# A change to a kernel

A Trainium2 kernel in Tile. Each change is traced through the code before it is run; then its result is given, and at the end why.

## The inputs

From the reference program:

~~~python
D_MODEL = 1024
BATCH = 1
SEQ = 512
DEPTH = 2
HEAD_DIM = 64
A_GROUPS = ((128, 1), (512, 4), (2048, 16))
A_HEADS_PER_GROUP = 4
A_HEADS = A_HEADS_PER_GROUP * len(A_GROUPS)
A_WIDTH = A_HEADS * HEAD_DIM
B_HEADS = D_MODEL // HEAD_DIM
B_WIDTH = B_HEADS * HEAD_DIM
N_A = DEPTH // 2
N_B = DEPTH - N_A
D_FF = 2816
CONV_W = 3
ROPE_DIM = HEAD_DIM // 4
ROPE_THETA = 500000.0
BLK = 128
EPS = 1e-6
NEG = -1e30
kernel_name = "yoco_dilated_fox_convffn_trunk"
_drawn_inputs = setup_inputs
def setup_inputs(seed: int = 0) -> dict:
    key = jax.random.key(seed)
    ks = jax.random.split(key, 14)
    def nrm(k, shape, fan_in):
        return jax.random.normal(k, shape, jnp.float32) * fan_in ** -0.5
    return {
        "x": jax.random.normal(ks[0], (BATCH, SEQ, D_MODEL), jnp.float32),
        "norm_gains": 1.0 + 0.05 * jax.random.normal(ks[1], (DEPTH, 4, D_MODEL), jnp.float32),
        "w_qkv_a": nrm(ks[2], (N_A, D_MODEL, 3 * A_WIDTH), D_MODEL),
        "w_o_a": nrm(ks[3], (N_A, A_WIDTH, D_MODEL), A_WIDTH),
        "w_q_b": nrm(ks[4], (N_B, D_MODEL, B_WIDTH), D_MODEL),
        "w_o_b": nrm(ks[5], (N_B, B_WIDTH, D_MODEL), B_WIDTH),
        "kv_norm": 1.0 + 0.05 * jax.random.normal(ks[6], (D_MODEL,), jnp.float32),
        "w_kvf": nrm(ks[7], (D_MODEL, 2 * B_WIDTH + B_HEADS), D_MODEL),
        "b_f": 3.0 + 0.5 * jax.random.normal(ks[8], (B_HEADS,), jnp.float32),
        "w_up": nrm(ks[9], (DEPTH, D_MODEL, 2 * D_FF), D_MODEL),
        "conv_w": nrm(ks[10], (DEPTH, CONV_W, 2 * D_FF), CONV_W),
        "conv_b": 0.01 * jax.random.normal(ks[11], (DEPTH, 2 * D_FF), jnp.float32),
        "w_down": nrm(ks[12], (DEPTH, D_FF, D_MODEL), D_FF),
    }
def setup_inputs(seed=0):
    import zlib
    import numpy as np
    out = dict(_drawn_inputs(seed))
    spreads = {}
    factors = {'conv_b': 4.734}
    for name, (base, spread) in spreads.items():
        noise = np.random.default_rng([zlib.crc32(name.encode()), seed]).standard_normal(out[name].shape)
        drawn = base * np.exp(spread * noise) if base else spread * noise
        out[name] = __import__('jax').numpy.asarray(drawn.astype(out[name].dtype))
    for name, factor in factors.items():
        out[name] = (out[name] * factor).astype(out[name].dtype)
    return out
~~~

## The kernel

This version passes the check below. Parts that the changes do not touch are left out, as marked.

~~~python
import itertools
from contextlib import ExitStack
import concourse.bass as bass
import concourse.tile as tile
from concourse import mybir
from concourse.masks import make_identity
from concourse._compat import with_exitstack
F32 = mybir.dt.float32
F32R = mybir.dt.float32r
BF16 = mybir.dt.bfloat16
AF = mybir.ActivationFunctionType
ALU = mybir.AluOpType
D = 1024
T = 512
NB = 4
KD = D // 128
HD = 64
DFF = 2816
NF = DFF // 128
# ... lines 20 to 26 stand in the diff
LAST = 3
FILL = 26
class Weights:
    def __init__(self, nc, new_raw, new_pair, pieces):
        self.nc, self.new_raw, self.new_pair, self.pieces = nc, new_raw, new_pair, pieces
        self.ahead, self.ahead_dma = 4, 2
        self.raw, self.ready, self.half_done = {}, {}, []
        self.kept, self.added = {}, set()
        self.n_dma = self.n_split = self.n_get = 0
    def load(self, n):
        while self.n_dma < min(n, len(self.pieces)):
            raw = self.new_raw(self.n_dma)
            for dst, src in self.pieces[self.n_dma](raw):
                self.nc.sync.dma_start(dst, src)
            self.raw[self.n_dma] = raw
            self.n_dma += 1
    def high(self, minus=False):
        if self.n_split < len(self.pieces):
            self.load(self.n_split + 1 + self.ahead_dma)
            raw, pair = self.raw.pop(self.n_split), self.new_pair()
            for s in HALVES[self.n_split < 2]:
                self.nc.scalar.copy(pair[:, 0, s], raw[:, s])
            if minus:
                self.nc.scalar.activation(pair[:, 1], raw, AF.Copy, scale=-1.0)
            self.half_done.append((raw, pair))
    def low(self):
        if self.half_done:
            raw, pair = self.half_done.pop()
            for s in HALVES[self.n_split < 2]:
                self.nc.vector.tensor_tensor(pair[:, 1, s], raw[:, s], pair[:, 0, s].bitcast(F32), ALU.subtract)
            if self.n_split in self.kept:
                self.kept[self.n_split] = raw
            self.ready[self.n_split] = (pair[:, 0], pair[:, 1])
            self.n_split += 1
    def take(self, k):
        self.load(self.n_split + k + self.ahead_dma)
        raws = [self.raw.pop(self.n_split + i) for i in range(k)]
        self.n_split += k
        return raws
    def low_added(self):
        if self.half_done:
            raw, pair = self.half_done.pop()
# ... lines 69 to 71 left out
    def high_added(self):
        self.high(True)
        self.low_added()
    def split(self, n):
        while self.n_split < min(n, len(self.pieces)):
            if self.n_split in self.added:
                self.high_added()
                continue
            self.high()
            self.low()
    def get(self):
        self.n_get += 1
        self.split(self.n_get + self.ahead - 1)
        return self.ready.pop(self.n_get - 1)
@with_exitstack
def trunk_kernel(ctx, tc, x, norm_gains, w_qkv_a, w_o_a, w_q_b, w_o_b, kv_norm, w_kvf, b_f,
                 w_up, conv_w, conv_b, w_down, rope, out):
    nc = tc.nc
    act, dve, pool, pe, sp = nc.scalar, nc.vector, nc.gpsimd, nc.tensor, nc.sync
# ... lines 91 to 96 left out
    def t8(shape, dt=F32, name="t8"):
        return p8.tile(shape, dt, tag="t8", name=name)
    def t4(shape, dt=F32, name="t4"):
        return p4.tile(shape, dt, tag="t4", name=name)
# ... lines 101 to 139 left out
    dT = [tc.dram_tile([ND, 128, 2048], F32, name=f"dT{l}") for l in range(2)]
    def add_ffn(l):
        starts.append(len(pieces))
        for c in range(NF):
            if c in SEVEN:
# ... lines 145 to 149 left out
        for j in range(ND):
# ... lines 151 to 153 left out
        add_rows(w_down[l], range(1, NF, 2))
# ... lines 155 to 176 left out
    def new_raw(n):
        if n >= 6:
            return t4([128, 1024], name="wraw")
        if n % 2 == 0:
            early.append(t8([128, 2, 1024], name="wearly"))
        return early[-1][:, n % 2]
    W = Weights(nc, new_raw, lambda: t8([128, 2, 1024], F32R, name="w"), pieces)
    W.kept = {v0: None, v0 + 1: None}
    W.added = {n + i for n in starts for i in range(2 * SEVEN[0])}
    ctx.enter_context(tc.manual_schedule())
    h = cst.tile([128, NB, D], F32, name="h")
    H2 = (slice(0, 512), slice(512, 1024))
    def load_x(b, i):
        sp.dma_start(h[:, b, H2[i]], xv[b * 128:(b + 1) * 128, H2[i]])
    def load_gain(src, name):
        t = t4([128, D], name=name)
        sp.dma_start(t, bass.AP(tensor=src.tensor, offset=src.offset, ap=[[0, 128], [1, D]]))
# ... lines 194 to 204 left out
    sp.dma_start(g_rows, norm_gains[0, 0].rearrange("(k p) -> k p", p=128))
# ... lines 206 to 215 left out
    rp = t4([128, 8, 32], name="rope")
    sp.dma_start(rp, rope)
# ... lines 218 to 232 left out
    def mm3(o, ah, al, bh, bl, first, last, shared=False):
        pe.matmul(o, ah, bh, start=first, stop=False, skip_group_check=shared)
        pe.matmul(o, ah, bl, start=False, stop=False, skip_group_check=shared)
        pe.matmul(o, al, bh, start=False, stop=last, skip_group_check=shared)
    def rstd_h(b, r=None):
# ... lines 238 to 242 left out
        r = small(1, "rs") if r is None else r
        dve.reciprocal(r, sd)
        return r
    def normed(b, r, gain):
        xn = t4([128, D], name="xn")
        for s, g in zip(H2, gain):
            dve.scalar_tensor_tensor(xn[:, s], h[:, b, s], r, g, ALU.mult, ALU.mult)
        return xn
    def by_half(gain):
        return [gain[:, s] for s in H2]
    class Mix:
        def __init__(self, gain):
            self.gain, self.st = gain, {}
        def half(self, b, n, hf, o):
            self.part(b, n, o, H2[hf], n == 1)
        def part(self, b, n, o, s, last):
            if n == 0:
                self.st[b] = (small(2, "ss"), t4([128, D], name="mix"), small(1, "sd"), small(1, "vr"))
# ... lines 261 to 265 left out
            elif n == 0:
# ... lines 267 to 270 left out
        def add(self, b, parts=(slice(0, D),), done=None):
            _, m, sd, _ = self.st.pop(b)
            r = small(1, "rs")
            dve.reciprocal(r, sd)
            for s in parts:
                dve.scalar_tensor_tensor(h[:, b, s], m[:, s], r, h[:, b, s], ALU.mult, ALU.add)
                if done is not None:
                    done(s)
    def new_xT(name):
        hi = [t8([128, 4, T], F32R, name=f"{name}h{i}") for i in range(2)]
        lo = [t8([128, 4, T], F32R, name=f"{name}l{i}") for i in range(2)]
        return hi, lo
    def transpose_in(b, xn, xT):
        pts = []
        for i in range(2):
            pt = bank([128, 4, 128], name="xt_ps")
            pts.append(pt)
            for k in range(4):
                pe.transpose(pt[:, k, :], xn[:, (4 * i + k) * 128:(4 * i + k + 1) * 128], ident)
            s = slice(b * 128, b * 128 + 128)
            hi, lo = xT[0][i], xT[1][i]
            act.copy(hi[:, :, s], pt)
            dve.tensor_tensor(lo[:, :, s], pt, hi[:, :, s].bitcast(F32), ALU.subtract)
        return pts
    def xs(xT, kc, s):
        return xT[0][kc // 4][:, kc % 4, s], xT[1][kc // 4][:, kc % 4, s]
    def feat_mm(w, xT, o, s):
        wh, wl = (t.rearrange("p (k c) -> p k c", k=8) for t in w)
        for kc in range(KD):
            bh, bl = xs(xT, kc, s)
            mm3(o[:, s], wh[:, kc, :], wl[:, kc, :], bh, bl, kc == 0, kc == KD - 1)
    ALL, LO, HI = slice(0, 512), slice(0, 256), slice(256, 512)
    class Proj:
# ... lines 304 to 310 left out
        def step(self, kc, b, hf):
            ah, al = self.get_act(kc)
            w = self.weight(kc)
            s = slice(b * 128, b * 128 + 128)
            if kc == 0:
                self.banks[b, hf] = bank([128, 512], name="acc")
            mm3(self.banks[b, hf], ah[:, s], al[:, s], w[0][:, H2[hf]], w[1][:, H2[hf]], kc == 0, kc == self.KC - 1)
        def both(self, kc, b):
            if (kc, b) not in self.done:
                self.done.add((kc, b))
                for hf in range(2):
                    self.step(kc, b, hf)
        def finish(self, bd, ahead, hook=None):
            n = self.KC - self.R
            if hook is None:
# ... lines 326 to 332 left out
                    if b == 2:
                        hook()
                    for kc in range(n):
                        self.both(kc, b)
            for b in range(NB):
                for hf in range(2):
                    for i in range(self.R):
                        if b == 0 and hf == 0:
                            W.ahead = ahead + self.R - i
                        self.step(n + i, b, hf)
                    bd.half(b, hf, hf, self.banks[b, hf])
            W.ahead = 4
    class Boundary:
        order = (0, 1, 2, 3)
# ... lines 347 to 354 stand in the diff
            if n == 0:
                if i >= 2:
# ... lines 357 to 362 stand in the diff
            self.r[b] = rstd_h(b)
            self.xn[b] = normed(b, self.r[b], by_half(self.gain_next))
        def transpose(self, b):
# ... lines 366 to 373 stand in the diff
                return
            if b == 2:
                self.high = t8([128, 2, 4, 256], name="xsum")
            dve.tensor_tensor(self.high[:, 0, :, s], pts[0], self.low[:, 0, :, s], ALU.subtract)
            dve.tensor_tensor(self.high[:, 1, :, s], pts[1], self.high[:, 0, :, s], ALU.subtract)
        def sums(self):
            x, y = self.low, self.high
            dve.tensor_tensor(x[:, 0], x[:, 0], y[:, 1], ALU.subtract)
            dve.tensor_tensor(x[:, 1], x[:, 1], y[:, 1], ALU.subtract)
    class SharedBoundary(Boundary):
        order = (2, 3, 0, 1)
        def __init__(self, gain_mix, gains, name):
            super().__init__(gain_mix, None, name)
            self.gains = gains
        def half(self, i, n, hf, o):
            b = self.order[i]
            self.mix.half(b, n, hf, o)
            if (i, n) == (3, 0):
                self.transpose(self.order[1], lambda: self.norm(self.order[2]))
            elif n == 0 and i >= 1:
                self.norm(self.order[i - 1])
            if n == 1:
                self.mix.add(b)
            if (i, n) == (2, 1):
                self.transpose(self.order[0])
        def norm(self, b):
            self.r[b] = rstd_h(b)
            self.xn[b] = xn = t4([128, D], name="xn")
            dve.tensor_scalar(xn, h[:, b, :], self.r[b], None, ALU.mult)
        def transpose(self, b, later=None):
            if self.xT is None:
                self.xT = new_xT(self.name)
                self.nT = [t8([128, 4, T], name=f"nT{i}") for i in range(2)]
                self.kept = t8([128, 2, 2, 4, 128], name="xkept")
                self.xf = {}
            xn, s = self.xn.pop(b), slice(b * 128, b * 128 + 128)
            pts, xfs = [], []
            for i in range(2):
                pt = bank([128, 4, 128], name="xt_ps")
                for k in range(4):
                    pe.transpose(pt[:, k, :], xn[:, (4 * i + k) * 128:(4 * i + k + 1) * 128], ident)
                xf = self.kept[:, b - 2, i] if b >= 2 else t2([128, 4, 128], name="xf")
                dve.tensor_tensor(xf, pt, self.gains[:, 4 * i:4 * i + 4, None].to_broadcast([128, 4, 128]), ALU.mult)
                pts.append(pt)
                xfs.append(xf)
            for i, xf in enumerate(xfs):
                hi, lo = self.xT[0][i][:, :, s], self.xT[1][i][:, :, s]
                act.copy(hi, xf)
                dve.tensor_tensor(lo, xf, hi.bitcast(F32), ALU.subtract)
            if later is not None:
                later()
            for i, pt in enumerate(pts):
# ... lines 426 to 428 left out
        def sums(self, b):
# ... lines 430 to 438 left out
        def split_early(self, n):
            t = t8([128, 2, 4, 256], F32R, name="xs")
            for b in range(2):
                self.split_sum(t, self.xf[b][1 if n == 1 else 0], (slice(None), slice(None), slice(b * 128, b * 128 + 128)))
# ... lines 443 to 447 left out
        def split_late(self, i):
            t = t8([128, 2, 4, 256], F32R, name="xs")
# ... lines 450 to 454 left out
        def second(self, xT, kc):
            n, g = self.nT[kc // 4][:, kc % 4, :], self.gains[:, 8 + kc:9 + kc]
            hi, lo = xs(xT, kc, ALL)
            act.activation(hi, n, AF.Identity, scale=g)
            dve.scalar_tensor_tensor(lo, n, g, hi.bitcast(F32), ALU.mult, ALU.subtract)
    class Final:
        order = (2, 3, 0, 1)
# ... lines 462 to 464 left out
        def out(self, b):
            self.mix.add(b, H2, lambda s: sp.dma_start(outv[b * 128:(b + 1) * 128, s], h[:, b, s]))
        def half(self, i, n, hf, o):
            self.mix.half(self.order[i], n, hf, o)
            if n and i != 2:
                self.out(self.order[i])
        def part(self, b, n, o, s):
            self.mix.part(b, n, o, s, n == 2)
            if n != 1:
                self.out(b if n else self.order[2])
    def first_products(bd, n):
        bd.norm(3)
        outs = [bank([128, T], name="first") for _ in range(n)]
        ws = []
        for i, o in enumerate(outs):
            ws.append(W.get())
# ... lines 481 to 488 stand in the diff
    def load_conv(l):
        rows = t2([44, 4, 128], name="cv_rows")
        for j in range(3):
            sp.dma_start(rows[:, j, :], conv_w[l, j].rearrange("(c p) -> c p", p=128))
        sp.dma_start(rows[:, 3, :], conv_b[l].rearrange("(c p) -> c p", p=128))
        return rows
    def conv_columns(rows):
        pc = bank([128, 4, 44], name="cv_ps")
        for j in range(4):
            pe.transpose(pc[:, j, :], rows[:, j, :], ident[:44, :44])
        cp = sml.tile([128, 4, 44], F32, tag="conv", name="conv", bufs=2)
        dve.tensor_copy(cp, pc)
        return cp
    def down_sums(pairs, place, queue, lag, behind):
        live, n = [], len(pairs)
        for i in range(n + lag + behind):
            if i < n:
                l, j = pairs[i]
                a, b = place()
                live.append((a, b))
                r = w_down[l][j * 256:j * 256 + 256, :].rearrange("(c p) d -> c p d", p=128)
                sp.dma_start(a, r[0])
                sp.dma_start(b[:, 0:512], r[1, :, 512:1024])
                sp.dma_start(b[:, 512:1024], r[1, :, 0:512])
            if 0 <= i - lag < n:
                a, b = live[i - lag]
                dve.tensor_tensor(a[:, 0:512], a[:, 512:1024], a[:, 0:512], ALU.subtract)
                dve.tensor_tensor(a[:, 512:1024], b[:, 0:512], a[:, 512:1024], ALU.subtract)
                dve.tensor_tensor(b[:, 0:512], b[:, 0:512], a[:, 0:512], ALU.subtract)
                dve.tensor_tensor(b[:, 512:1024], b[:, 512:1024], b[:, 0:512], ALU.subtract)
            i -= lag + behind
            if i >= 0:
                l, j = pairs[i]
                for q, t in enumerate(live[i]):
                    queue[min(i, len(queue) - 1)].dma_start(dT[l][j, :, q * 1024:q * 1024 + 1024], t)
            yield
    def in_one():
        t = t8([128, 2, 1024], name="dsums")
        return t[:, 0], t[:, 1]
    def in_two():
        return [t4([128, 1024], name="dsums") for _ in range(2)]
    def ffn(l, bd, cp, nxt, ahead):
        hD = tc.dram_tile([NF, 128, T], F32, name="hD")
        sD = tc.dram_tile([ND, 128, 256], F32, name="sD")
# ... lines 533 to 539 left out
        def taps(c, banks, between=None):
            bb = t4([128, 2, T], name="bb")
            for i, ch in ((0, c), (1, NF + c)):
                first_tap(bb, i, banks[i], ch)
                other_taps(bb, i, banks[i], ch)
                if i == 0 and between is not None:
                    between()
            return bb
        gated = []
        def product():
            if gated:
                c, bb = gated.pop()
                hc[c] = t2([128, T], name="hc")
                pool.tensor_tensor(hc[c], bb[:, 0, :], bb[:, 1, :], ALU.mult)
                if c - 1 in hc:
                    pool.dma_start(hD[c - 1], hc.pop(c - 1))
        def glu(c, bb):
            act.activation(bb[:, 0, :], bb[:, 0, :], AF.Gelu_apprx_tanh)
            gated.append((c, bb))
        def post(c, banks, between=None, bb=None):
            product()
            if bb is None:
                bb = taps(c, banks, between)
# ... lines 563 to 568 stand in the diff
        def split_sums():
            src = {"T1": bd.high[:, 0], "T2": bd.high[:, 1], "T3": bd.low[:, 0], "T4": bd.low[:, 1]}
            bd.low = bd.high = None
            for X, parts in ((XB, (("T2", HI), ("T4", LO))), (XA, (("T3", HI), ("T1", LO)))):
                X += [t8([128, 4, T], F32R, name="xsh"), t8([128, 4, T], F32R, name="xsl")]
                for name, s in parts:
                    t = src.pop(name)
                    act.copy(X[0][:, :, s], t)
                    dve.tensor_tensor(X[1][:, :, s], t, X[0][:, :, s].bitcast(F32), ALU.subtract)
                    del t
                    yield
        halves = {}
        def seven_weights(c):
            r0, r1 = W.take(2)
            a = t8([128, 2, 512], F32R, name="wa")
            act.copy(a[:, 0], r0[:, 0:512])
            yield
            act.activation(a[:, 1], r0[:, 0:512], AF.Copy, scale=-1.0)
            pool.dma_start(a[:, 1], r0[:, 0:512], accum_op=ALU.add)
            yield
            b = t8([128, 2, 1024], F32R, name="w")
            act.copy(b[:, 0], r1)
            yield
# ... lines 592 to 596 left out
            del a, b
            yield
            sb = t4([128, 1024], name="wsum")
            dve.tensor_tensor(r0[:, 0:512], r0[:, 512:1024], r0[:, 0:512], ALU.subtract)
            dve.tensor_tensor(sb.rearrange("p (q c) -> p q c", q=2), r0.rearrange("p (q c) -> p q c", q=2),
                              r1[:, None, 512:1024].to_broadcast([128, 2, 512]), ALU.add)
            u = t8([128, 2, 1024], F32R, name="w")
            act.copy(u[:, 0], sb)
            yield
            dve.tensor_tensor(r0[:, 512:1024], r1[:, 0:512], sb[:, 0:512], ALU.subtract)
            v = t8([128, 2, 1024], F32R, name="w")
            act.copy(v[:, 0], r0)
            del r1
            w["S2"], w["S1"] = (u[:, :, H].rearrange("p s (k c) -> p s k c", k=4) for H in H2)
            w["S3"], w["S4"] = (v[:, :, H].rearrange("p s (k c) -> p s k c", k=4) for H in H2)
            yield
            dve.tensor_tensor(u[:, 1], sb, u[:, 0].bitcast(F32), ALU.subtract)
            del u, sb
# ... lines 615 to 629 stand in the diff
                return
            if c not in gens:
# ... lines 632 to 647 stand in the diff
            pair_load(j + 1)
            k = acts[j]
            dve.tensor_tensor(k[:, s3_], k[:, a11], k[:, s1_], ALU.subtract)
            dve.tensor_tensor(k[:, s1_], k[:, s1_], k[:, s2_], ALU.add)
            dve.tensor_tensor(k[:, s2_], k[:, s1_], k[:, a11], ALU.subtract)
            pool.dma_start(sD[j], k[:, s2_])
        def pair_highs(j):
            raws[j] = [*W.take(2), acts.pop(j)]
            one[j] = [t8([128, 2, 1024], F32R, name="w") for _ in range(3)]
            for w, r in zip(one[j], raws[j]):
                act.copy(w[:, 0], r)
        def pair_lows(j):
            parts = [*zip(one[j], raws.pop(j))]
            for w, r in (parts[2], parts[0], parts[1]):
                dve.tensor_tensor(w[:, 1], r, w[:, 0].bitcast(F32), ALU.subtract)
        def load_two(j):
            if j < ND:
                later2[j] = k, r4 = t4([128, 768], name="dact2"), t2([128, 512], name="dt4")
                sp.dma_start(k[:, 0:256], sD[j])
                sp.dma_start(k[:, 256:768], hD[2 * j + 1])
                sp.dma_start(r4, dT[l][j, :, 1536:2048])
        def pair_two(j):
            if j >= ND:
# ... lines 671 to 673 left out
            k, r4 = later2.pop(j)
            w, ac = t8([128, 2, 1024], F32R, name="w"), t8([128, 2048], F32R, name="w")
# ... lines 676 to 686 left out
        def product_of(o, a, q, w, c, bp, first=False):
            s = slice(q * 256 + bp * 128, q * 256 + bp * 128 + 128)
            mm3(o, a[0][:, s], a[1][:, s], w[0][:, c], w[1][:, c], first, False, True)
# ... lines 690 to 696 left out
        def combine_one(bp):
            a, b, c, d = db[bp, 0], db[bp, 1], db[bp + 2, 0], db[bp + 2, 1]
            p1, u, u3 = (t2([128, 512], name="dsum") for _ in range(3))
# ... lines 700 to 709 left out
        def p_12(j, bp, part=slice(0, 512)):
            product_of(db[bp, 1][:, part], two[j][0], 0, two[j][1], slice(512 + part.start, 512 + part.stop), bp)
# ... lines 712 to 714 left out
        def run(steps):
            for _ in steps:
                pass
        def down(nxt, ahead):
            pair_highs(3)
# ... lines 720 to 722 left out
            for j in range(1, ND - 2):
# ... lines 724 to 726 left out
                if j + 3 < ND:
                    pair_sums(j + 3)
                    pair_lows(j + 2)
                    pair_highs(j + 3)
                elif j + 3 == ND:
# ... lines 732 to 735 left out
            for bp in range(2):
                for j in (ND - 2, ND - 1):
# ... lines 738 to 740 left out
            one.clear()
# ... lines 742 to 746 left out
            last = range(ND - LAST, ND)
            for j in range(2, ND - 2):
                for bp in range(2):
                    p_21(j, bp)
                if 2 <= j - 2 < ND - LAST - 2:
                    p_1(j - 2, 0)
                    p_1(j - 2, 1)
                    two.pop(j - 2)
                pair_two(j + 3)
            W.n_get += 3 * ND
            for i, b in enumerate(nxt.order):
                if ahead and i < 2:
                    W.split(W.n_split + 1)
                if b >= 2:
                    nxt.half(i, 0, 1, db[b, 1])
                    for j in range(ND - 2, ND):
# ... lines 763 to 769 left out
                if nxt.narrow and i == NB - 1:
                    for n, (start, stop) in enumerate(((512, 768), (0, 512), (768, 1024))):
                        for j in last:
                            if start:
                                p_12(j, b, slice(start - 512, stop - 512))
# ... lines 775 to 777 left out
                        nxt.part(b, n, o, slice(start, stop))
# ... lines 779 to 790 left out
        def up(w, o, kcs):
            wh, wl = (t.rearrange("p (k c) -> p k c", k=8) for t in w)
            for kc in kcs:
                bh, bl = xs(xT, kc, ALL)
                mm3(o, wh[:, kc, :], wl[:, kc, :], bh, bl, kc == 0, kc == KD - 1)
        base = W.n_get
        S0 = SEVEN[0]
        W.ahead = 2 * S0 - 3
        first = first_products(bd, 4)
        xT = bd.xT
        W.ahead = 1
        W.split(base + 2 * S0)
        bd.sums()
        step(S0, 4)
        for _ in split_sums():
            pass
# ... lines 807 to 816 stand in the diff
            banks = [bank([128, T], name="up") for _ in range(2)]
            prod(banks[0][:, HI], halves[c].pop("A11"), (xT[0][0], xT[1][0], LO), True)
            s1 = t2([128, 256], name="csum")
            act.copy(s1, banks[0][:, HI])
            return banks, s1
# ... lines 822 to 830 stand in the diff
                banks, s1 = opened
                opened = None
                w = halves.pop(c)
                W.n_get += 2
                o1, o2, o3, o4 = banks[0][:, LO], banks[0][:, HI], banks[1][:, LO], banks[1][:, HI]
                u2, s7 = (t2([128, 256], name="csum") for _ in range(2))
                prod(o2, w.pop("S2"), (*XB, HI))
                prod(o3, w.pop("S3"), (*XA, HI), True)
                product()
                bb = half_taps or t4([128, 2, T], name="bb")
                cb, prev = before
                for i, ch in ((1, NF + cb), (0, cb)):
                    if i == 0 or half_taps is None:
                        first_tap(bb, i, prev[i], ch)
                        other_taps(bb, i, prev[i], ch)
                half_taps = None
                step(n)
                act.copy(u2, o2)
                step(n)
                prod(o1, w.pop("A12"), x21)
                prod(o2, w.pop("S1"), (*XA, LO))
                glu(cb, bb)
                act.copy(s7, o3)
                if m in SEVEN:
                    step(m, 2)
                if n in SEVEN:
                    step(n)
                dve.tensor_tensor(o1, o1, s1, ALU.add)
                if m in SEVEN:
                    step(m)
                prod(o3, w.pop("A22"), (*XB, LO))
                dve.tensor_tensor(o4, o2, s7, ALU.add)
                dve.tensor_tensor(o3, o3, u2, ALU.add)
                if n in SEVEN:
                    step(n)
                half_taps = t4([128, 2, T], name="bb")
                first_tap(half_taps, 1, banks[1], NF + c)
                if m in SEVEN:
                    opened = open_seven(m)
                    step(m)
# ... lines 871 to 877 stand in the diff
                banks = [bank([128, T], name="up") for _ in range(2)]
                for s in range(2):
                    if s == 0 and begun:
                        w, banks[0] = begun
                        up(*begun, range(4, KD))
# ... lines 883 to 902 stand in the diff
                pair_sums(0)
        post(*before, lambda: pair_lows(1))
        pair_highs(2)
        pair_sums(3)
        pair_lows(2)
        product()
        pool.dma_start(hD[NF - 1], hc.pop(NF - 1))
        down(nxt, ahead)
        W.ahead = 4
    st0 = sml.tile([128, 4, 8], F32, tag="st0", name="st0", bufs=1)
    st = sml.tile([128, 3, 4, 8], F32, tag="st", name="st", bufs=1)
    xT = new_xT("xa")
    xP = new_xT("xp")
    xn = {}
# ... lines 917 to 923 left out
    def reorder(i, *blocks):
        for b in blocks:
            for part in range(2):
                src = by_fourth(xT[part][i][:, :, b * 128:b * 128 + 128])
                dst = xP[part][i].rearrange("p k (r l) -> p k r l", r=4)[:, :, :, b * 32:b * 32 + 32]
                pool.tensor_copy(dst, src.bitcast(F32))
    def ax(g, b, kc):
        return xs(xP if g else xT, kc, slice(b * 128, b * 128 + 128))
    qks, qkT, PT, V = {}, {}, {}, {}
    def qk_post(g, b, o):
        if b == 0:
            qks[g] = t8([128, 4, 8, HD], name=f"qk{g}")
# ... lines 936 to 946 left out
    def qk_transpose(g, b):
# ... lines 948 to 951 left out
        if b == 0:
            qkT[g] = t8([128, 4, 4, 128], name=f"qkT{g}")
        dve.tensor_copy(qkT[g][:, b], o)
    P = {}
    def softmax(g, b, hd, s, mask, p):
        keep = st[:, g, b] if g else st0[:, b]
        dve.tensor_tensor_reduce(p, s, mask, -0.125, BIG, ALU.add, ALU.min, keep[:, hd:hd + 1])
        act.activation(p, p, AF.Exp, bias=keep[:, hd:hd + 1], scale=-1.0, accum_out=keep[:, 4 + hd:5 + hd])
    def scores(g, b):
# ... lines 961 to 964 left out
        for hh in range(2):
            hs_ = slice(64 * hh, 64 * hh + 64)
# ... lines 967 to 982 left out
    def p_transpose(g, b):
        if b == 0:
            PT[g] = [t8([128, 4, 4, 128], name=f"PT{g}_{i}") for i in range(2 if g == 0 else 1)]
        for pr in range(len(PT[g])):
            p = P.pop((g, b, pr))
# ... lines 988 to 998 left out
    def stat_out():
        sp.dma_start(sd.rearrange("(b p) c -> p b c", p=128), st0)
    def stat_in():
        sp.dma_start(st[:, 0], sd.rearrange("(l r) c -> l r c", r=4))
    fac = {}
    def factors():
# ... lines 1005 to 1017 left out
        for g in range(3):
            fac[g] = t4([128, 4, 4, HD], name="fac")
            (pool.tensor_copy if g else dve.tensor_copy)(fac[g], f[:, g, :, :, None].to_broadcast([128, 4, 4, HD]))
    ow = {}
    def pv(g, pr):
        o = bank([128, T], name="o_ps")
        for b in range(4):
            for hh in range(2):
                hd = 2 * pr + hh
                ov = o[64 * hh:64 * hh + 64, b * 128:(b + 1) * 128]
                vs = slice(hd * 64, hd * 64 + 64)
# ... lines 1029 to 1047 left out
    def combine(g, pr):
        t = ow.pop((g, pr))
        if pr == 0:
            OT[g] = t8([128, 2, 2, T], F32R, name=f"OT{g}")
        act.copy(OT[g][:, 0, pr, :], t)
        dve.tensor_tensor(OT[g][:, 1, pr, :], t, OT[g][:, 0, pr, :].bitcast(F32), ALU.subtract)
    def v_proj0(between):
        banks = []
        ws = [[t.rearrange("p (k c) -> p k c", k=4) for t in W.get()] for _ in range(2)]
        for b in range(4):
# ... lines 1058 to 1064 left out
            if b == 1:
                V[0] = t4([128, 4, 256], name="V0")
            if b % 2:
                for i in range(2):
                    act.activation(V[0][:, b - 1 + i, :], banks[b // 2][:, i], AF.Copy, scale=scale_of(0, b - 1 + i))
                for f in between[b // 2]:
# ... lines 1071 to 1074 left out
    W.ahead = 1
# ... lines 1076 to 1085 left out
    def split0(b, i, ks=range(4)):
        s = slice(b * 128, b * 128 + 128)
        parts = [(xT[0][i][:, k, s], xT[1][i][:, k, s], x_ps.pop((b, 4 * i + k)),
# ... lines 1089 to 1096 left out
    def qk0(b, *pieces, between=None):
# ... lines 1098 to 1100 left out
        for s in pieces:
# ... lines 1102 to 1104 left out
            for x, w, k in ((0, wh, 0), (1, wh, 0), (0, wh, 1), (1, wh, 1), (0, wl, 0), (0, wl, 1)):
                kc = 2 * s + k
                if w is wh and x == 0 and k and between is not None:
                    between()
                pe.matmul(o, ax(0, b, kc)[x], w[:, k, :], start=kc == 0 and x == 0 and w is wh,
                          stop=kc == KD - 1 and w is wl)
# ... lines 1111 to 1116 left out
    qk0(0, 0, between=L(transpose0, 1, 0))
    split0(1, 0, (0, 1))
    split0(0, 0, (2, 3))
    qk0(1, 0, between=L(transpose0, 2, 0))
# ... lines 1121 to 1124 left out
    qk0(0, 1, between=L(transpose0, 3, 0))
# ... lines 1126 to 1156 left out
    W.ahead = 4
    qk_post(0, 3, qk_banks[3])
    sums = down_sums([(1, 6), (1, 7)], in_two, [sp], 1, 3)
    next(sums)
# ... lines 1161 to 1163 left out
    def wide_proj(g, name, post, between, late=None):
        banks = [bank([128, T], name=name) for _ in range(4)]
        for s in range(4):
# ... lines 1167 to 1170 left out
            for b in range(4):
# ... lines 1172 to 1175 left out
                if s == 3:
                    post(g, b, banks[b])
            for f in between[s]:
                f()
            next(down0)
    def v_post(g, b, o):
        if b == 0:
            for i in (1, 2):
                V[i] = t4([128, 4, 256], name=f"V{i}")
        act.activation(V[1][:, b, :], o[:, 0:256], AF.Copy, scale=scale_of(1, b))
        dve.tensor_scalar(V[2][:, b, :], o[:, 256:512], scale_of(1, b), None, ALU.mult)
    down0 = down_sums([(0, j) for j in range(10)], in_one, [sp], 1, 1)
    v_proj0([[L(qk_transpose, 0, 0), L(qk_transpose, 0, 1)],
             [L(qk_transpose, 0, 2), L(qk_transpose, 0, 3), L(scores, 0, 0), L(scores, 0, 1), L(next, sums)]])
    wide_proj(1, "qk_ps", qk_post, [
        [L(p_transpose, 0, 0)],
        [L(scores, 0, 2), L(scores, 0, 3), L(p_transpose, 0, 1), L(next, sums)],
        [L(p_transpose, 0, 2), L(next, sums)],
        [stat_out, L(p_transpose, 0, 3), L(next, sums)]])
    wide_proj(2, "qk_ps", qk_post, [
        [L(qk_transpose, 1, 0), L(qk_transpose, 1, 1), L(next, sums)],
# ... lines 1197 to 1212 left out
    pv(2, 1)
    weigh(1, 0)
    combine(0, 1)
    weigh(1, 1)
    combine(1, 0)
    weigh(2, 0)
    combine(1, 1)
    weigh(2, 1)
    rows = load_conv(0)
    grow = t2([16, 128], name="g_rows")
    sp.dma_start(grow[0:8, :], kv_norm.rearrange("(k p) -> k p", p=128))
    sp.dma_start(grow[8:16, :], norm_gains[1, 0].rearrange("(k p) -> k p", p=128))
    gcol = sml.tile([128, 16], F32, tag="gcol", name="gcol", bufs=1)
    cp = []
# ... lines 1227 to 1237 stand in the diff
    wfg = sml.tile([128, 8, 32], F32, tag="wfg", name="wfg", bufs=1)
    pool.memset(wfg, 0.0)
    dve.tensor_tensor(wfg[:, :, 0:16], wf, gcol[:, 0:8, None].to_broadcast([128, 8, 16]), ALU.mult)
    bfc = sml.tile([128, 1], F32, tag="bfc", name="bfc", bufs=1)
    pool.memset(bfc, 0.0)
    for q in range(4):
        sp.dma_start(bfc[32 * q:32 * q + 16], b_f.rearrange("(p o) -> p o", o=1))
    bd2 = SharedBoundary(load_gain(norm_gains[0, 3], "gain03"), gcol, "xk")
    def values(banks, w, s, blocks):
        for b in blocks:
            for k in range(2):
                kc = 2 * s + k
                ah, al = xs(bd2.xT, kc, slice(b * 128, b * 128 + 128))
                mm3(banks[b], ah, al, w[0][:, k, :], w[1][:, k, :], kc == 0, kc == KD - 1, True)
# ... lines 1252 to 1263 left out
    bd2.early = lambda: first_value(bd2.order[0])
    ffn(0, bd, cp[0], bd2, 4)
# ... lines 1266 to 1268 left out
    def keys(c):
        o = bank([128, T], name="k_ps")
        feat_mm(W.get(), bd2.xT, o, ALL)
        keep_keys(c, o)
    def keep_keys(c, o):
        if c % 2 == 0:
            kst[c // 2] = t8([128, 4, T], F32R, name=f"kst{c // 2}")
# ... lines 1276 to 1279 left out
    def gates():
# ... lines 1281 to 1288 left out
        yield
# ... lines 1290 to 1292 left out
        yield
# ... lines 1294 to 1298 left out
        yield
# ... lines 1300 to 1303 left out
        for q in range(4):
            r = slice(32 * q, 32 * q + 16)
            dve.tensor_tensor(zz[:, q * 128:q * 128 + 128], z[r], lg[r], ALU.subtract)
        yield
# ... lines 1308 to 1312 left out
        yield
    Vt = {}
    def keep_values(hf, b, o):
        if hf not in Vt:
            Vt[hf] = t8([128, 4, 512], name=f"Vt{hf}")
# ... lines 1318 to 1321 left out
    def load_ck(j, queue=sp):
        t = t4([128, 2, T], name="ck")
# ... lines 1324 to 1339 left out
    def q_high(j):
        if j >= 8:
            return
        if j % 2 == 0:
            qT[j // 2] = t8([128, 2, 2, T], F32R, name="qst")
        act.copy(query_parts(j)[0], qps[j][0])
    def q_low(j):
# ... lines 1347 to 1349 left out
        dve.tensor_tensor(lo, qps.pop(j)[0], hi.bitcast(F32), ALU.subtract)
    first, second = bd2.order[:2], bd2.order[2:]
# ... lines 1352 to 1354 left out
    def split_raw(raw):
        w = t8([128, 2, 1024], F32R, name="w")
# ... lines 1357 to 1359 left out
    W.ahead = 1
    chain = [W.kept.pop(v0 + s) for s in range(2)]
    for s in range(2):
        add_rows_to(chain[s], 2 * s, 1)
    first_value(first[1])
# ... lines 1365 to 1368 left out
    t3 = [t4([128, 1024], name="wraw") for _ in range(2)]
    for s in range(2):
        sp.dma_start(by_two(t3[s]), values_cols(2 * s, 1))
        add_rows_to(t3[s], 4 + 2 * s, 1)
    values(va, wv[2], 2, first)
    bd2.transpose(second[0])
    values(va, wv[3], 3, first)
    wv.clear()
    ko, kw = {}, {}
    def key_half(c, half):
        if c not in ko:
            ko[c], kw[c] = bank([128, T], name="k_ps"), W.get()
        feat_mm(kw[c], bd2.xT, ko[c], half)
    key_half(0, HI)
    bd2.transpose(second[1])
    bd2.sums(second[0])
# ... lines 1385 to 1387 left out
    keep_keys(0, ko.pop(0))
    del kw[0]
    W.split(W.n_split + 1)
    key_half(1, LO)
    keep_keys(1, ko.pop(1))
    del kw[1]
    bd2.sums(second[1])
    bd2.split_early(1)
    keys(2)
    next(gate)
# ... lines 1398 to 1402 left out
    def sums_mm(o, S, w, s, bp):
        t = slice(bp * 128, bp * 128 + 128)
# ... lines 1405 to 1416 left out
    del w1
# ... lines 1418 to 1422 left out
    next(gate)
    all_sums(vc, bd2.S3, w3)
    del w3, t3
# ... lines 1426 to 1428 left out
    def combine_values(bp):
        b, c, d, p = vb[bp], vc[bp], vd[bp], p1.pop(2 + bp)
        u, u3 = (t2([128, 512], name="vsum") for _ in range(2))
# ... lines 1432 to 1442 left out
    del w2, S2
    w4 = [split_raw(raw) for raw in chain]
    del chain
    for b in first:
        keep_values(0, b, va[b])
    for bp in range(2):
        for s in range(2):
            t = slice(bp * 128, bp * 128 + 128)
            for k in range(2):
                kc = 2 * s + k
                mm3(vb[bp], S4[:, 0, kc, t], S4[:, 1, kc, t], w22[s][0][:, k, :], w22[s][1][:, k, :], False, False, True)
        keep_values(1, 2 + bp, vb[bp])
        keep_values(1, bp, vd[bp])
    del w22, S4
    W.ahead = 2
    W.split(W.n_split + 1)
    for bp in range(2):
        for s in range(2):
            for k in range(2):
                kc = 4 + 2 * s + k
                ah, al = xs(bd2.xT, kc, slice(bp * 128, bp * 128 + 128))
# ... lines 1464 to 1470 stand in the diff
                q_part(0, i)
                if i == 0:
                    next(gate)
                if i == 1:
                    next(down1)
            q_high(0)
            q_low(0)
        keys(c)
        if c < 6:
            W.split(W.n_split + 1)
            for kc in range(4 * c - 16, 4 * c - 12):
                if kc % 4 == 0:
                    for part, name in zip(xTq, ("xqh", "xql")):
                        part.append(t8([128, 4, T], F32R, name=f"{name}{kc // 4}"))
# ... lines 1485 to 1492 stand in the diff
    cq = sml.tile([128, 4, 16], F32, tag="cq", name="cq", bufs=1)
    dve.tensor_copy(cq, cqp)
    next(down1)
    load_ck(0)
    prob = {}
    bia = {}
    def f_bias(j, i):
        n = (i + 1) * 128
        bias = t4([128, 2, T], name="bias")
        for hh in range(2):
            hd = 2 * j + hh
            pool.tensor_scalar(bias[:, hh, :n], cks[j][:, hh, :n], -1.0, cq[:, i, hd:hd + 1], ALU.mult, ALU.add)
        pool.affine_select(bias[:, :, n - 128:n], bias[:, :, n - 128:n], pattern=[[0, 2], [-1, 128]],
                           compare_op=ALU.is_ge, fill=NEG, base=0, channel_multiplier=1)
        bia[j, i] = bias
    def f_scores(j, i0):
        if i0 == 0:
            o = [bank([128, 2, 256], name="s_ps") for _ in range(2)]
            s = [[o[hh][:, i] for hh in range(2)] for i in range(2)]
        else:
            s = [[bank([128, T], name="s_ps") for _ in range(2)] for _ in range(2)]
        q, k = query_parts(j), key_parts(j)
        for i in range(2):
            nn = max((i0 + i + 1) * 128, 256)
            qs = slice((i0 + i) * 128, (i0 + i + 1) * 128)
            for n, (a, b) in enumerate(((0, 0), (1, 0), (0, 1))):
                for hh in range(2):
                    rows = slice(64 * hh, 64 * hh + 64)
                    pe.matmul(s[i][hh][:, :nn], q[a][rows, qs], k[b][rows, :nn], start=n == 0, stop=n == 2)
        return s
    def f_exp(j, i, s):
        n = (i + 1) * 128
        p = bia.pop((j, i))
# ... lines 1526 to 1540 left out
    def f_transpose(j, i):
        p, _ = prob.pop((j, i))
# ... lines 1543 to 1554 left out
    def f_pv(j, i):
# ... lines 1556 to 1564 left out
        del pT[j, i, 0], pT[j, i, 1]
    def f_out_high(j):
        o = ops[j]
        if j % 2 == 0:
            OTb[j // 2] = t8([128, 2, 2, T], F32R, name=f"OTb{j // 2}")
        t = OTb[j // 2]
        act.copy(t[:, 0, j % 2, :], o)
    def f_out_low(j):
        o, t = ops.pop(j), OTb[j // 2]
        dve.tensor_tensor(t[:, 1, j % 2, :], o, t[:, 0, j % 2, :].bitcast(F32), ALU.subtract)
    def sums_between(l, j):
        t = t8([128, 2, 1024], name="dsums")
# ... lines 1577 to 1581 left out
        yield
        dve.tensor_tensor(a[:, 0:512], a[:, 512:1024], a[:, 0:512], ALU.subtract)
        yield
        dve.tensor_tensor(a[:, 512:1024], b[:, 0:512], a[:, 512:1024], ALU.subtract)
        yield
        dve.tensor_tensor(b[:, 0:512], b[:, 0:512], a[:, 0:512], ALU.subtract)
        dve.tensor_tensor(b[:, 512:1024], b[:, 512:1024], b[:, 0:512], ALU.subtract)
        yield
        pool.dma_start(dT[l][j].rearrange("p (q d) -> p q d", q=2), t)
        yield
# ... lines 1592 to 1595 left out
    W.ahead, W.ahead_dma = 1, 1
# ... lines 1597 to 1602 left out
    next(down1)
    M = len(pairs)
    sums, idle = {}, itertools.repeat(None)
    for j, m in ((2, 2), (3, 6), (4, 10), (5, 14)):
        g = sums_between(1, j)
        for i in ((m, 1), (m + 1, 1), (m + 1, 2), (m + 2, 0), (m + 2, 1)):
            sums[i] = g
    for m in range(M + 2):
# ... lines 1611 to 1627 left out
        for a in range(2):
# ... lines 1629 to 1633 left out
            next(sums.get((m, a), idle))
# ... lines 1635 to 1642 left out
            if live and (j, i) >= (6, 1):
                W.low()
            if live and (j, i) >= (6, 0) and W.n_split < wo + 4:
                W.high()
        if live and i0 == 0:
            q_low(j + 1)
            if j < 6:
                W.high(minus=True)
        if live and i0 == 2 and j:
            f_out_low(j - 1)
        next(sums.get((m, 2), idle))
    f_out_low(7)
    W.ahead, W.ahead_dma = 4, 2
    cp = conv_columns(load_conv(1))
    bd = Boundary(load_gain(norm_gains[1, 1], "gain11"), load_gain(norm_gains[1, 2], "gain12"), "xc")
    po.finish(bd, 4)
    ffn(1, bd, cp, Final(load_gain(norm_gains[1, 3], "gain13")), 0)
# ... lines 1660 to 1690 left out
~~~

## The check

Each version is built for the chip and then run in the instruction-level simulator with its race detector on. The run must end, and the outputs must be finite and agree with the reference within bounds. A version can fail by a data race, a semaphore race, a deadlock, NaN or inf, wrong values, a read of memory that it has not written, or a refusal by the build. The simulator fills memory that was never written with NaN and refuses most reads of bytes that still belong to an earlier tile. Tile gives a tile its slot at its first write; tiles of one tag take their slots in the order in which the code first writes them, while other ready work may be reordered; a deadlock over slots is found when the kernel is built.

## Change 1, to the kernel above

~~~diff
--- before.py
+++ after.py
@@ -20,7 +20,7 @@
 EPS = 1e-6
 NEG = -1e30
 BIG = 3.0e38
-SEVEN = tuple(range(3, 19))
+SEVEN = tuple(range(3, 21))
 ND = NF // 2
 WARM = 6, 3
 HALVES = [(slice(0, 1024),), (slice(0, 512), slice(512, 1024))]
@@ -347,8 +347,8 @@
         narrow = False
         def __init__(self, gain_mix, gain_next, name):
             self.mix, self.gain_next, self.name = Mix(gain_mix), gain_next, name
-            self.xn, self.r = {}, {}
-            self.xT = None
+            self.xn, self.r, self.pts = {}, {}, {}
+            self.xT, self.beside = None, iter(())
         def half(self, i, n, hf, o):
             b = self.order[i]
             self.mix.half(b, n, hf, o)
@@ -357,6 +357,9 @@
                     self.transpose(self.order[i - 2])
                 if i >= 1:
                     self.norm(self.order[i - 1])
+                if i >= 2:
+                    self.keep(self.order[i - 2])
+                next(self.beside, None)
             else:
                 self.mix.add(b)
         def norm(self, b):
@@ -366,8 +369,9 @@
             if self.xT is None:
                 self.xT = new_xT(self.name)
                 self.low = t8([128, 2, 4, 256], name="xlow")
-            pts = transpose_in(b, self.xn.pop(b), self.xT)
-            s = slice(b % 2 * 128, b % 2 * 128 + 128)
+            self.pts[b] = transpose_in(b, self.xn.pop(b), self.xT)
+        def keep(self, b):
+            pts, s = self.pts.pop(b), slice(b % 2 * 128, b % 2 * 128 + 128)
             if b < 2:
                 for i, pt in enumerate(pts):
                     act.copy(self.low[:, i, :, s], pt)
@@ -481,8 +485,10 @@
             feat_mm(ws[i], bd.xT, o, LO)
             if i == 0:
                 bd.transpose(2)
+                bd.keep(2)
             if i == 2:
                 bd.transpose(3)
+                bd.keep(3)
         for w, o in zip(ws, outs):
             feat_mm(w, bd.xT, o, HI)
         return outs
@@ -563,6 +569,8 @@
             else:
                 first_tap(bb, 0, banks[0], c)
                 other_taps(bb, 0, banks[0], c)
+                if between is not None:
+                    between()
             glu(c, bb)
         xT = None
         XA, XB = [], []
@@ -615,15 +623,11 @@
             yield
             dve.tensor_tensor(v[:, 1], r0, v[:, 0].bitcast(F32), ALU.subtract)
         def plain_weights(c):
-            for _ in range(2):
-                if c < NF - 2:
-                    W.high_added()
-                else:
-                    W.high()
-                    yield
-                    W.low()
-                if c < NF - 2:
-                    yield
+            W.high_added()
+            yield
+            W.high()
+            yield
+            W.low()
         gens = {}
         def step(c, n=1):
             if c >= NF or c < 0:
@@ -632,16 +636,12 @@
                 gens[c] = (seven_weights if c in SEVEN else plain_weights)(c)
             for _ in range(n):
                 next(gens[c], None)
-        def prepare(c, part):
-            n = c + 2
-            if n < NF and n not in SEVEN:
-                step(n, 2 if part == 0 and n < NF - 2 else 1)
         acts, one, two, raws, later2 = {}, {}, {}, {}, {}
         H = slice(0, 512), slice(512, 1024)
         a11, s1_, s3_, s2_ = (slice(i * 256, i * 256 + 256) for i in range(4))
         def pair_load(j):
             if j < ND:
-                acts[j] = k = t8([128, 1024], name="dact")
+                acts[j] = k = (t8 if j > 1 else t4)([128, 1024], name="dact")
                 sp.dma_start(k[:, 0:512], hD[2 * j])
                 sp.dma_start(k[:, s2_], hD[2 * j + 1, :, 256:512])
         def pair_sums(j):
@@ -807,10 +807,8 @@
         step(S0, 2)
         post(0, first[0:2])
         step(S0, 2)
-        post(1, first[2:4])
-        del first
         begun = opened = half_taps = None
-        before = None
+        before = 1, first[2:4]
         def prod(o, w, x, start=False):
             half_mm(o, w, x[0:2], x[2], start)
         def open_seven(c):
@@ -822,9 +820,6 @@
         for c in range(2, NF):
             if c == NF - 4:
                 pair_load(0)
-            if c == NF - 3:
-                sums = down_sums([(l, ND - 1), (1, 8 + l)], in_one, [pool], 1, 0)
-                next(sums)
             m, n = c + 1, c + 2
             if c in SEVEN:
                 x21, x22 = [(xT[0][i], xT[1][i], s) for i, s in ((1, LO), (1, HI))]
@@ -871,7 +866,11 @@
                 else:
                     begun = W.get(), bank([128, T], name="up")
                     up(*begun, range(4))
-                    step(n)
+                    XA.clear()
+                    XB.clear()
+                    step(m)
+                    pair_highs(0)
+                    pair_sums(1)
                 other_taps(half_taps, 1, banks[1], NF + c)
                 prod(o2, w.pop("S4"), x22)
             else:
@@ -883,20 +882,18 @@
                         begun = None
                     else:
                         up(W.get(), banks[s], range(KD))
-                    if c == NF - 2:
-                        next(sums)
-                    if s == 0 and before:
+                    if s == 0 and m in SEVEN:
+                        opened = open_seven(m)
+                        step(n, 2)
+                    if s == 0:
                         post(*before, (lambda: pair_lows(0)) if c == NF - 1 else None, half_taps)
                         half_taps = None
                         if c >= NF - 2:
                             pair_highs(c - NF + 2)
                             pair_sums(c - NF + 3)
-                    if s == 0:
-                        prepare(c, 0)
-                        if m in SEVEN:
-                            opened = open_seven(m)
-                    prepare(c, 1 + s)
-                    if n in SEVEN:
+                    if n not in SEVEN:
+                        step(n, 2 - s)
+                    elif s == 1:
                         step(n, 2)
             before = c, banks
             if c == NF - 3:
@@ -1227,11 +1224,13 @@
     def late():
         combine(2, 0)
         combine(2, 1)
+        next(bd.beside)
         cp.append(conv_columns(rows))
         pg = bank([128, 16], name="g_ps")
         pe.transpose(pg, grow, ident[:16, :16])
         dve.tensor_copy(gcol, pg)
     bd = Boundary(load_gain(norm_gains[0, 1], "gain01"), load_gain(norm_gains[0, 2], "gain02"), "xb")
+    bd.beside = down_sums([(0, ND - 1)], in_one, [sp], 1, 1)
     Proj(6, 4, lambda kc: (OT[kc // 2][:, 0, kc % 2, :], OT[kc // 2][:, 1, kc % 2, :])).finish(bd, 4, late)
     wf = t2([128, 8, 16], name="wf")
     sp.dma_start(wf, w_kvf[:, 2048:2064].rearrange("(k p) c -> p k c", p=128))
@@ -1464,7 +1463,7 @@
                 mm3(vc[bp], ah, al, w4[s][0][:, k, :], w4[s][1][:, k, :], False, False, True)
         keep_values(0, bp, vc[bp])
     del w4
-    down1 = down_sums([(1, j) for j in range(2)], in_two, [pool, sp], 1, 1)
+    down1 = down_sums([(1, j) for j in (8, 9, 10, 0, 1)], in_two, [pool] * 4 + [sp], 1, 1)
     for c in range(4, 8):
         if c == 7:
             for i in range(4):
@@ -1485,8 +1484,7 @@
                 bd2.second(xTq, kc)
         if c < 6:
             next(gate)
-        if c == 6:
-            next(down1)
+        next(down1)
     cqp = bank([128, 4, 16], name="cq_ps")
     for b in range(4):
         pe.transpose(cqp[:, b, :], c8[0][:, b * 128:(b + 1) * 128], ident[:16, :16])
~~~

### Trace

1. The hunks in order.
 - `SEVEN` grows from 3..18 to 3..20.
 - `Boundary` gains `pts` and `beside`. `transpose` splits into `transpose` and `keep` (PSUM `xt_ps`, t8 `xlow`/`xsum`), and `half` calls `keep` and `next(self.beside, None)`.
 - `first_products` calls `keep(2)` and `keep(3)`.
 - `post` runs `between` when `bb` is given.
 - `plain_weights` becomes `high_added`, `high`, `low` with three steps, and `prepare` goes.
 - `pair_load` uses t4 for j 0 and 1.
 - `post(1, ...)` moves into the loop through `before`, and `del first` goes.
 - The in-loop `down_sums` goes.
 - The c=20 tail clears XA and XB and runs `step(m)`, `pair_highs(0)`, `pair_sums(1)`.
 - The plain branch is reordered.
 - `late` and `bd.beside` sum pair (0,10).
 - `down1` covers 8, 9, 10, 0, 1 of layer 1, with a `next` on every trip.

2. Every `keep` needs a matching `transpose`. In `Boundary.half`, i=2 n=0 gives transpose(0), norm(1), keep(0); i=3 gives transpose(1), norm(2), keep(1). `first_products` does norm(3), transpose and keep of 2, then of 3. So `low` exists from transpose(0), and `high` is allocated at keep(2) before use. `s` is recomputed as `b % 2 * 128`. `bd.sums()` comes later. `SharedBoundary` overrides `half` and `transpose` and never reaches `keep`; both `first_products` calls receive a plain `Boundary`. Every entry is popped once.

3. Does `keep` read PSUM alongside another engine? For b<2 ACT copies `pt`, and for b>=2 DVE subtracts from it. The hi copy and lo subtraction read the same tile. Tile serializes two engines on one bank of a tile, and pushing `keep` past `norm` only moves program order. The two `xt_ps` tiles live slightly longer.

4. `dT` coverage. Layer 0: `down0` writes 0..9 and `beside` writes 10. Layer 1: `sums` writes 6 and 7, `sums_between` 2..5, `down1` 8, 9, 10, 0, 1. All 22 are covered, so `load_two` and its companions have a writer for each; what remains is whether every generator is driven to its end.

5. `beside`: n=1, lag 1, behind 1 gives three trips. `late` makes the first (load), `half(0,0)` the second (four DVE subtractions), `half(1,0)` the third (two sp stores). Later calls return None by the default. `late` uses a bare `next`; its `combine(2,0)` pops `ow`, so a second call would already break, and the first call finds a trip. `bd.beside` is set after `bd` is built and before `finish(bd, 4, late)`. The sp store waits for DVE work emitted one trip earlier, which needs only the earlier sp load: no circle.

6. `down1`: n=5 gives 7 trips. Calls: c=4, 5, 6 give three; c=7 at i==1 the fourth; end of c=7 the fifth; after `cqp` the sixth; the later `next(down1)` the seventh. Stores fall on trips 3 to 7 for pairs 8, 9, 10, 0, 1, queues pool four times and then sp. The last store is issued on the last available call, so nothing is lost and no StopIteration escapes.

7. Weight bookkeeping, relative to the start of the ffn. After `W.split(base + 6)`, `n_split` is 6; step(3,4) takes pieces 6 and 7. c=2: two gets raise `n_get` from 4 to 6, from ready pieces. step(3) totals 4+2+2=8, matching the seven yields plus tail of `seven_weights`, so `halves[3]` is full. c=4 receives 2 steps at s=0 and 2 at s=1, then 4 at c=3 through `step(m...)`. A middle trip, c=10: n=12 gets step, step, and two conditional steps, four in all; m=11 gets 2+1+1: again eight.

8. Last trips. c=18: n=20 gets four steps, taking 40 and 41. c=19: m=20 gets its other four; n=21 is outside `SEVEN`, so only two unconditional steps run: `high_added` on piece 42 and `high` on 43. c=20: `n_get` becomes 42, `W.get()` makes it 43 and pops piece 42, already ready; `split(43)` does nothing with `n_split` 43. `step(m)` then runs `low`, giving ready[43] and `n_split` 44. `pair_highs(0)` takes 44 and 45, with no half pending. c=21 s=1 gets 43. The order stays exact. `low_added`'s body is left out; its accumulate path is the one used for the first pieces.

9. Pair order. `pair_load(0)` at c=18; end of c=19, `pair_sums(0)` loads 1; c=20 `pair_highs(0)`, `pair_sums(1)` loads 2; c=21 `pair_lows(0)` inside `post`, then `pair_highs(1)`, `pair_sums(2)`; after the loop `pair_lows(1)`, `pair_highs(2)`, `pair_sums(3)`, `pair_lows(2)`. At c=21 `half_taps` is not None, so the new `between()` in the `else` of `post` is precisely what runs `pair_lows(0)`. hD[0..5] are long written by c=20.

10. Is channel 1 gated correctly? At c=2, `post(1, first[2:4], None, None)` goes through `taps`, after `product()` of 0. At c=3 `product()` forms hc[1] and stores hD[0]; `before` is (2, banks) and `half_taps` None, so both taps are done. No channel is skipped. At c=21 `post` handles 20, and the final `post` handles 21.

11. PSUM at c=2: first[2:4], two of c=2 and two opened make six banks; first[0:2] are read before by `post(0)`. The eight suffice if tiles are freed after their accessors. Does the surviving name `first` pin four banks? In the earlier code, `before`, `banks` and `prev` remain bound during `down`, which accumulates in db[0..3, 0..1], eight banks; `down_sums` also keeps every tile in `live`. Bound names thus did not hold slots there, and the suspicion largely closes, though the release rule is not printed.

12. XA and XB are cleared at c=20 after S2, S3, S1 and A22; the following `prod(o2, w.pop("S4"), x22)` reads xT, as does plain c=21. Slot demand in t8 and t4 cannot be totalled because pool sizes are left out. The extra t8 in `late` is short-lived, and two `dact` tiles move to t4. A slot deadlock near c=20, with `one[0]`, `one[1]`, `dact` and the c=21 weights close together, stays possible but unshown.

13. Weighing: all generators end, all indices match, and every moved read has an earlier writer. The riskiest new access is c=21's weight fetch beside `pair_highs(0)`, closed by `step(m)` completing `low` before the `take`. Residual risk is slot pressure causing a deadlock. The forecast is a pass.

Verdict before the run: it passes the check (chance of passing: 70 in 100).

### Result

The version passed the check.

## Why change 1 passed

A near version read memory that it had not written, or went out of bounds:

~~~text
RuntimeError: Attempt to read data for sbuf tensor w_4701 (id: 467) accessed memory that's potentially conflicting with
  - w_4288 (line 98, id: 432)
~~~

From that version to this one:

~~~diff
--- before.py
+++ after.py
@@ -570,4 +570,6 @@
                 first_tap(bb, 0, banks[0], c)
                 other_taps(bb, 0, banks[0], c)
+                if between is not None:
+                    between()
             glu(c, bb)
         xT = None
~~~

The easiest place to break was the last trip of the loop, c=21. `SEVEN` now reaches 20, so trip 20 leaves `half_taps` set, and `post(*before, (lambda: pair_lows(0)) if c == NF - 1 else None, half_taps)` enters `post` with `bb` given. That sends it down the `else` branch, past `taps(c, banks, between)`. Only the added `between()` in that branch calls `pair_lows(0)`, which writes `w[:, 1]` of the three `one[0]` tiles; `pair_highs(0)` wrote only `w[:, 0]`.

The near version differs by those two lines alone. There the low halves stay unwritten in slots that earlier t8 tiles had used, and a later read meets those bytes. The message fits: a tile `w_4701` read while its bytes conflict with `w_4288`. That `w_4701` is one of the `one[0]` tiles is likely; the message does not name the reader. The rule, from the message and the check, is that most reads of bytes still belonging to an earlier tile are refused.

In the kernel before the change, `SEVEN` ended at 18. A plain trip then reset `half_taps` to None, so trip 21 went through `taps`, which does call `between`.

The trace in hindsight. The forecast was right. Step 9 decided it: at c=21 `half_taps` is set and the `between()` in the `else` branch is what runs `pair_lows(0)`. The near version's failure confirms this. Step 13 ranked the c=21 weight fetch above it; that ordering by `step(m)` also recounts correctly (`n_split` 43, then 44, then pieces 44 and 45). The recount holds too for the seven trips of `down1`, the three of `beside`, and the eight steps per `seven_weights`. Step 11 rested on an unprinted release rule and step 12 on unprinted pool sizes; the pass settles both doubts for the build and simulator, with nothing run on a chip. Step 8 left the body of `low_added` unseen.

To carry over. When a loop range is widened so that a last trip takes another branch of a helper, check that a callback passed to that helper still runs on that branch, and which tile halves only that callback writes.
